# A change to a kernel

A Trainium2 kernel in raw Bass. Each change is traced through the code before it is run; then its result is given, and at the end why.

## The inputs

From the reference program:

~~~python
D_MODEL = 1024
BATCH = 1
SEQ = 512
DEPTH = 1
HEAD_DIM = 64
D_MIX = D_MODEL
A_HEADS = D_MIX // 2 // HEAD_DIM
A_KV = A_HEADS // 4
B_HEADS = D_MIX // 2 // HEAD_DIM
B_KV = B_HEADS // 4
D_A = A_HEADS * HEAD_DIM
D_B = B_HEADS * HEAD_DIM
KV_A = A_KV * HEAD_DIM
KV_B = B_KV * HEAD_DIM
N_HEADS_TOTAL = A_HEADS + B_HEADS
SWA_WINDOW = 128
ATTN_BLOCK = 128
CMP_LEN = 32
CMP_STRIDE = 16
CMP_HIDDEN = 256
SEL_LEN = 64
SEL_TOPK = 16
NSA_WINDOW = 512
NSA_Q_CHUNK = 32
N_NSA_BRANCHES = 3
N_BUCKETS = 32
MAX_DISTANCE = 128
FORCE_BONUS = 1e4
EPS = 1e-6
PROJ_SIZES = (D_A, KV_A, KV_A, D_A,
              D_B, KV_B, KV_B, KV_B, KV_B, KV_B, KV_B, D_B, B_HEADS * N_NSA_BRANCHES)
D_PROJ = sum(PROJ_SIZES)
CONV_WIDTH = D_MODEL
CONV_K = 3
RET_HEADS = 4
RET_QK_DIM = D_MODEL // RET_HEADS
RET_V_DIM = 2 * RET_QK_DIM
RET_QK = RET_HEADS * RET_QK_DIM
RET_V = RET_HEADS * RET_V_DIM
CHUNK = 128
ROPE_BASE = 10000.0
D_FF = -(-8 * D_MODEL // (3 * 256)) * 256
def setup_inputs(seed=0):
    out = dict(first_inputs(seed))
    for name, value in second_inputs(seed + 1).items():
        if name != "x":
            out[name + "_2"] = value
    return out
def setup_inputs(seed=0):
    import zlib
    import numpy as np
    out = dict(_drawn_inputs(seed))
    spreads = {}
    factors = {'b_ada': 8.0,
     'norm_gain': 3.95,
     'b_nsa_gate': 8.0,
     'q_gain_a': 8.0,
     'k_gain_a': 8.0,
     'sinks': 32.564,
     'q_gain_b': 8.0,
     'k_gain_cmp': 8.0,
     'k_gain_sel': 8.0,
     'k_gain_win': 8.0,
     'cmp_pos_k': 8.0,
     'w_cmp_k1': 3.727,
     'w_cmp_k2': 3.877,
     'rel_bias': 2.795,
     'g_ret_2': 14.527,
     'g_ffn_2': 5.334}
    for name, (base, spread) in spreads.items():
        noise = np.random.default_rng([zlib.crc32(name.encode()), seed]).standard_normal(out[name].shape)
        drawn = base * np.exp(spread * noise) if base else spread * noise
        out[name] = __import__('jax').numpy.asarray(drawn.astype(out[name].dtype))
    for name, factor in factors.items():
        out[name] = (out[name] * factor).astype(out[name].dtype)
    return out
~~~

## The kernel

This version passes the check below. Parts that the changes do not touch are left out, as marked.

~~~python
from contextlib import ExitStack
import numpy as np
import concourse.bass as bass
from concourse import mybir
F32 = mybir.dt.float32
F32R = mybir.dt.float32r
ACT = mybir.ActivationFunctionType
ALU = mybir.AluOpType
AX = mybir.AxisListType.X
P = 128
S = 512
NI = S // P
D = 1024
KT = D // P
SLOTS = 4
AHEAD = 2
HD = 64
# ... lines 18 to 22 left out
RET_HEADS = 4
STRIP = S + (NI - 1) * P
D_FF = 2816
FT = D_FF // P
KC, VC, KA, VA, KS, VS, KW, VW, QA, QB, ZA, ZB = 0, 1, 2, 3, 4, 5, 6, 7, 8, 12, 16, 20
IN_COLS = [1792, 1920, 512, 640, 2048, 2176, 2304, 2432]
Q_COLS = [0, 1280]
Z_COLS = [768, 2560]
GB_COL = 3072
GA_COL, GR_COL = 9216, 10240
# ... lines 33 to 39 stand in the diff
_, O_Z, O_GB, O_WO, O_CONV, O_YA, O_QKV, O_GATE, O_YR, O_O, O_FF, O_DOWN = (
    sum(PHASE_OUTS[:n]) for n in range(len(PHASE_OUTS)))
N_OUTS = sum(PHASE_OUTS)
U_PAIRED = 18
NORM_TILES = [QA, QA + 1, QA + 2, QA + 3, QB, QB + 1, QB + 2, QB + 3, KA, KS, KW]
NORM_GAINS = [0, 0, 0, 0, 1, 1, 1, 1, 2, 4, 5]
NORM_GROUPS = [(0, 4), (4, 8), (8, 11)]
# ... lines 47 to 54 stand in the diff
class Step:
    def __init__(self, s):
        self.group, n = divmod(s, 8)
        self.i, self.branch = divmod(self.group, 3)
        self.j, self.g = divmod(n, 2)
        self.head = 4 * self.g + self.j
# ... lines 61 to 70 left out
class Own:
    def __init__(self, eng, sem):
        self.eng, self.sem, self.base, self.n, self.it, self.per = eng, sem, 0, 0, None, 0
# ... lines 74 to 77 left out
    def wait(self):
        v = self.base + self.n
        self.eng.wait_ge(self.sem, v if self.it is None else self.it * self.per + v)
    def begin(self, it, per, first=0):
        self.base += self.n
        self.n, self.it, self.per = 0, it, per
        self.base -= first * per
        self.first = first
    def end(self, count):
        assert self.n == self.per, (self.n, self.per)
        self.base += self.first * self.per + count * self.per
        self.n, self.it = 0, None
def at(it, per, base):
    return base if it is None else it * per + base
def hybrid_block(nc, x, c, w_ada, b_ada, norm_gain, w_in, b_nsa_gate, q_gain_a, k_gain_a, sinks,
# ... lines 93 to 98 left out
    with ExitStack() as stack:
        KB = 1024
        BASE = 16512
        def sb(name, shape, kb, dt=F32):
            return nc.alloc_sbuf_tensor_at(name, shape, dt, offset=BASE + int(kb * KB))
        def sem(name):
            return stack.enter_context(nc.semaphore(name))
        raw = sb("w_raw", [P, SLOTS, KT, P], 0)
        whi = sb("w_hi", [P, SLOTS, KT, P], 16, F32R)
        wlo = sb("w_lo", [P, SLOTS, KT, P], 32, F32R)
# ... lines 109 to 114 left out
        col = const("columns", [P, N_VEC])
# ... lines 116 to 129 left out
        msq = const("mean_squares", [P, NI])
        rstd = const("rstd", [P, NI])
# ... lines 132 to 146 left out
        lg = const("log_decay", [P, 8])
# ... lines 148 to 156 left out
        R = 60
# ... lines 158 to 191 left out
        g_hi = sb("g_hi", [P, KT, S], R, F32R)
        g_lo = sb("g_lo", [P, KT, S], R + 16, F32R)
# ... lines 194 to 198 left out
        tt = sb("temps", [P, 5, S], R + 88)
        a_hi = sb("a_hi", [P, KT, S], R + 99, F32R)
        a_lo = sb("a_lo", [P, KT, S], R + 115, F32R)
        ret = sb("ret", [P, 16, S], R + 48)
        ret_hi = sb("ret_hi", [P, 16, S], R + 48, F32R)
# ... lines 204 to 211 stand in the diff
        k_hi = sb("k_hi", [P, 2, S], R + 107, F32R)
        k_lo = sb("k_lo", [P, 2, S], R + 111, F32R)
        v_hi = sb("v_hi", [P, NI, S], R + 115, F32R)
# ... lines 215 to 221 stand in the diff
        head_sum = sb("head_sum", [P, S], R + 88)
        head_sq = sb("head_sq", [P, 2, S], R + 90)
        head_ssq = sb("head_ssq", [P, S], R + 94)
        val = sb("ret_val", [P, S], R + 96)
        val2 = sb("ret_val2", [P, S], 56)
        val3 = sb("ret_val3", [P, S], 58)
        sig_r = sb("sigmoid_r", [P, KT, S], R + 131)
# ... lines 229 to 241 left out
        ps = nc.alloc_psum_tensor("ps", [P, 8, S], F32)
        raw_in = [sem(f"raw_in{s}") for s in range(SLOTS)]
        raw_in2 = [sem(f"raw_in2_{s}") for s in range(SLOTS)]
        hi_done, lo_done = sem("hi_done"), sem("lo_done")
        unit_done = sem("unit_done")
        evac = sem("evac")
# ... lines 248 to 264 left out
        def pe_unit(pe, it, per, u, per_o, o, mov_hi, mov_lo, kts=KT, k0=0, first=True, last=True,
                    hi_sem=None, lo_sem=None, base=0):
            slot, bank = u % SLOTS, ps[:, o % 4]
            pe.wait_ge(hi_done, at(it, per, u + 1))
            pe.wait_ge(lo_done, at(it, per, u + 1))
            if first and o >= 4:
                pe.wait_ge(evac, at(it, per_o, o - 3))
            passes = ((whi, mov_hi, hi_sem), (wlo, mov_hi, None), (whi, mov_lo, lo_sem))
            for n, (w, mov, ready) in enumerate(passes):
                for k in range(kts):
                    if ready is not None:
                        pe.wait_ge(ready, base + k0 + k + 1)
                    mm = pe.matmul(bank, w[:, slot, k], mov[:, k0 + k],
                                   start=first and n == 0 and k == 0,
                                   stop=last and n == 2 and k == kts - 1)
            mm.then_inc(unit_done, 1)
        def act_convert(act, it, per, u, kts=KT):
            slot = u % SLOTS
            act.wait_ge(raw_in[slot], at(it, 4 * per, 16 * (u // SLOTS + 1)))
            if u < U_PAIRED:
                act.wait_ge(raw_in2[slot], at(it, 4 * per, 16 * (u // SLOTS + 1)))
            if u >= SLOTS:
                act.wait_ge(unit_done, at(it, per, u - 3))
            act.activation(whi[:, slot, 0:kts], raw[:, slot, 0:kts], ACT.Copy).then_inc(hi_done, 1)
        def dve_convert(dve, it, per, u, kts=KT):
            slot = u % SLOTS
            dve.wait_ge(hi_done, at(it, per, u + 1))
            nc.vector.tensor_tensor(wlo[:, slot, 0:kts], raw[:, slot, 0:kts], whi[:, slot, 0:kts].bitcast(F32),
                                    ALU.subtract).then_inc(lo_done, 1)
        def act_out(act, it, per, u, dst, o, func, scale=1.0):
            count = at(it, per, u + 1)
            apart(act, it)
            act.wait_ge(unit_done, count)
            act.activation(dst, ps[:, o % 4], func, scale=scale).then_inc(evac, 1)
# ... lines 299 to 304 stand in the diff
            return t[:, bass.ds(it * per + n, 1)].rearrange("p a n -> p (a n)")
        def col_of(t, it, per, n):
            return t[:, n:n + 1] if it is None else t[:, bass.ds(it * per + n, 1)]
        w_in_v = w_in[0].rearrange("(k p) n -> p k n", p=P)
        w_out_v = w_out[0].rearrange("(k p) n -> p k n", p=P)
        w_in2_v = w_in_2[0].rearrange("(k p) n -> p k n", p=P)
# ... lines 311 to 319 left out
        def _(sp):
            for first, src in ((V_C, c), (V_ADA, b_ada), (V_NORM, norm_gain)):
                n = src.shape[1] // P
                sp.dma_start(vec[first:first + n, :], src.rearrange("a (m p) -> (a m) p", p=P)).then_inc(m["vec_in"], 16)
            sp.dma_start(x_tok[:], x[0].rearrange("(i p) d -> p i d", p=P)).then_inc(m["x_in"], 16)
            for k in range(KT):
                sp.dma_start(ada[:, k], w_ada_v[:, k, 0:2048]).then_inc(ada_in[k // 2], 16)
            def load(it, per, u, src, kts=KT):
                slot = u % SLOTS
                if u >= SLOTS:
                    converted = at(it, per, u - 3)
                    apart(sp, it)
                    sp.wait_ge(hi_done, converted)
                    sp.wait_ge(lo_done, converted)
                sp.dma_start(raw[:, slot, 0:kts], src).then_inc(raw_in[slot], 16)
            def load_pair(u, dst, dst2, src, src2):
                if u >= SLOTS:
                    sp.wait_ge(hi_done, u - 3)
# ... lines 338 to 343 stand in the diff
            for u in range(4):
                load_halves(u, IN_COLS[u])
            sp.wait_ge(m["line_out"], 16)
            sp.wait_ge(m["far_done"], 1)
            for k in range(0, KT, 4):
                sp.dma_start(ada_g[:, k:k + 4], w_ada_v[:, k:k + 4, 2048:3072]).then_inc(m["adag_in"], 16)
# ... lines 350 to 363 left out
            def wide(n):
                return bass.ds(n, P)
            with sp.Fori(0, 2) as it:
                for k in range(4):
                    load(it, 4, U_WO + k, w_out_v[:, :, wide(it * 512 + k * P)])
            with sp.Fori(0, 2) as it:
                for t in range(4):
                    for n, off in enumerate((0, 2048, 1024)):
                        load(it, 12, U_CONV + 3 * t + n, w_in2_v[:, :, wide(it * 512 + off + t * P)])
            with sp.Fori(0, 4) as it:
# ... lines 374 to 394 stand in the diff
                    load(it, 8, U_YR + k, w_yr_v[:, 8 * half:8 * half + 8, wide(it * 512 + (k // 2) * P)])
            with sp.Fori(0, 2) as it:
                for k in range(4):
                    load(it, 4, U_O + k, w_o_v[:, :, wide(it * 512 + k * P)])
            with sp.Fori(0, FT // 2) as it:
                for t in range(2):
                    load(it, 4, U_FF + 2 * t, w_g_v[:, :, wide(it * 256 + t * P)])
                    load(it, 4, U_FF + 2 * t + 1, w_u_v[:, :, wide(it * 256 + t * P)])
# ... lines 403 to 407 left out
            for n, i in enumerate(FIN_ORDER):
                sp.wait_ge(m["fin_a"], n + 1)
                sp.wait_ge(m["fin_d"], n + 1)
                sp.dma_start(out[0].rearrange("(i p) d -> p i d", p=P)[:, i], out_tok[:, i]).then_inc(m["out_done"], 16)
            sp.wait_ge(m["out_done"], 16 * NI)
        @block.gpsimd
        def _(pool):
# ... lines 415 to 426 left out
            own(g.affine_select(out=half_sel[:, 0:1], in_=half_sel[:, 0:1], compare_op=ALU.is_ge, fill=0.0,
                                base=HD - 1, pattern=[[0, 1]], channel_multiplier=-1))
            own(g.affine_select(out=half_sel[:, 1:2], in_=half_sel[:, 1:2], compare_op=ALU.is_ge, fill=0.0,
                                base=-HD, pattern=[[0, 1]], channel_multiplier=1))
# ... lines 431 to 455 left out
            def rsqrt(dst, src, n, parts=P):
                return g.tensor_tensor(dst, src, minus_half[0:parts, :].to_broadcast([parts, n]), ALU.pow)
# ... lines 458 to 468 left out
            for n, (w, t) in enumerate(((w_cmp_k1, KC), (w_cmp_v1, VC))):
# ... lines 470 to 472 left out
                pool.wait_ge(evac, t + 1)
# ... lines 474 to 479 left out
            for n, (a, b) in enumerate(NORM_GROUPS):
                if n == 1:
                    pool.wait_ge(m["kms_done"], 1)
                    rsqrt(kc_rs[0:NC_PAD, :], kc_ms[0:NC_PAD, :], 2, NC_PAD).then_inc(m["krs_done"], 1)
                pool.wait_ge(m["hms_done"], n + 1)
                rsqrt(rstd_h[:, 8 * a:8 * b], msq_h[:, 8 * a:8 * b], 8 * (b - a)).then_inc(m["hrs_done"], 1)
            def norm_rs(q):
                pool.wait_ge(nrm["ms_done"], q + 1)
                rsqrt(rstd[:], msq[:], NI).then_inc(nrm["rs_done"], 1)
            norm_rs(0)
            pool.dma_start(cos_t[:], rope_cos).then_inc(m["tab_in"], 16)
            pool.dma_start(sin_t[:], rope_sin).then_inc(m["tab_in"], 16)
            pool.wait_ge(nrm["t_done"], KT)
            pool.dma_start(x1_dram, x_t[:]).then_inc(m["spill_done"], 16)
            pool.wait_ge(m["al_done"], 8)
            g.iota(delta[:], [[1, STRIP]], base=-(NI - 1) * P, channel_multiplier=-1,
# ... lines 496 to 522 stand in the diff
            norm_rs(2)
        @block.scalar
        def _(act):
            a = nc.scalar
            act.wait_ge(m["col_done"], 1)
            a.activation(csilu[:], col[:, V_C:V_C + 8], ACT.Silu).then_inc(m["csilu_done"], 1)
            for h in range(16):
                act.wait_ge(m["line_mm"], h + 1)
                a.activation(line[:, h], ps[:, 4 + h % 3, 0:LINE], ACT.Copy).then_inc(m["line_ev"], 1)
            act.wait_ge(m["line_ev"], 16)
            a.activation(line_far[:], line[:, 8:16, 0:1].rearrange("p h n -> p (h n)"), ACT.Copy).then_inc(m["far_done"], 1)
            act.wait_ge(m["x_in"], 16)
            for i in range(NI):
                if i:
                    act.wait_ge(m["sumsq_done"], i)
                a.activation(sqx[:], x_tok[:, i], ACT.Square, accum_out=sumsq[:, i:i + 1]).then_inc(m["sumsq_done"], 1)
            for k in range(KT):
                act.wait_ge(m["x_tr"], k + 1)
                a.activation(x_t[:, k], ps[:, k % 4], ACT.Copy).then_inc(m["x_ev"], 1)
# ... lines 542 to 633 left out
            def out_and_square(it, per, u, per_o, o, q, t, scale):
                act_out(act, it, per, u, t[:, o % 2], o, ACT.Copy, scale)
                count = at(it, per_o, q * KT + o - NORM_O[q] + 1)
                apart(act, it)
                act.wait_ge(nrm["x_done"], count)
                a.activation(t[:, 2 + o % 2], tile_of(x_t, it, per_o, o - NORM_O[q]), ACT.Square).then_inc(nrm["xsq_done"], 1)
            def round_norm(q, dst, t):
                for k in range(KT):
                    act.wait_ge(nrm["t_done"], q * KT + k + 1)
                    a.activation(dst[:, k], t[:, k], ACT.Copy).then_inc(nrm["h_done"], 1)
# ... lines 644 to 650 left out
            with act.Fori(0, 2) as it:
                for t in range(4):
# ... lines 653 to 655 left out
                    count = at(it, 4, t + 1)
                    apart(act, it)
                    act.wait_ge(m["af_done"], count)
                    a.activation(tile_of(a_hi, it, 4, t), tt[:, t % 2], ACT.Copy).then_inc(m["ah_done"], 1)
            with act.Fori(0, 4) as it:
                for t in range(2):
                    act_convert(act, it, 4, U_YA + 2 * t + AHEAD)
                    act_out(act, it, 4, U_YA + 2 * t, tt[:, t], O_YA + 2 * t, ACT.Sigmoid)
# ... lines 664 to 723 stand in the diff
                    if k % 2:
                        act_out(act, it, 8, U_YR + k, yr_t[:, (k // 2) % 2], O_YR + k // 2, ACT.Copy)
                        count = at(it, 4, k // 2 + 1)
                        apart(act, it)
                        act.wait_ge(m["mg_done"], count)
                        a.activation(tile_of(m_hi, it, 4, k // 2), mg_t[:], ACT.Copy).then_inc(m["mh_done"], 1)
            with act.Fori(0, 2) as it:
# ... lines 731 to 734 left out
            with act.Fori(0, FT // 2) as it:
                for t in range(2):
# ... lines 737 to 740 left out
                    count = at(it, 2, t + 1)
                    apart(act, it)
                    act.wait_ge(m["prod_done"], count)
                    a.activation(tile_of(act_hi, it, 2, t), tt[:, 4], ACT.Copy).then_inc(m["fh_done"], 1)
# ... lines 745 to 755 left out
        def _(dve):
# ... lines 757 to 825 left out
            def cmp_input(n):
# ... lines 827 to 832 left out
                for half in range(2):
                    src = bass.AP(shifted[:].tensor, shifted[:, half, 0:1].offset,
# ... lines 835 to 935 left out
            for s in range(STEPS):
# ... lines 937 to 961 left out
                if G >= 0 and part in (2, 3, 4):
# ... lines 963 to 974 left out
                    elif part == 3:
# ... lines 976 to 982 left out
                        dst = o_tmp if branch else oa
# ... lines 984 to 1063 left out
            with dve.Fori(0, 2) as it:
                own.begin(it, 16)
                for t in range(4):
# ... lines 1067 to 1082 left out
                    dve.wait_ge(evac, at(it, 12, O_CONV + 3 * t + 3))
# ... lines 1084 to 1086 left out
                    v.tensor_tensor(tile_of(a_lo, it, 4, t), tt[:, t % 2], tile_of(a_hi, it, 4, t).bitcast(F32),
                                    ALU.subtract).then_inc(m["al_done"], 1)
                    dve.wait_ge(m["al_done"], at(it, 4, t + 1))
                own.end(2)
            with dve.Fori(0, 4) as it:
                own.begin(it, 2)
                for t in range(2):
                    dve_convert(dve, it, 4, U_YA + 2 * t + AHEAD)
                    dve_convert(dve, it, 4, U_YA + 2 * t + 1 + AHEAD)
                    dve.wait_ge(evac, at(it, 4, O_YA + 2 * t + 2))
                    own(v.tensor_tensor(tile_of(ya, it, 2, t), tt[:, t], tt[:, 2 + t], ALU.mult))
                own.end(4)
# ... lines 1099 to 1112 stand in the diff
                            own(ins)
                        else:
# ... lines 1115 to 1198 stand in the diff
                    dve_convert(dve, it, 8, U_YR + k + AHEAD)
                    if k % 2:
                        t = k // 2
                        dve.wait_ge(evac, at(it, 4, O_YR + t + 1))
                        own(v.tensor_tensor(yr_t[:, t % 2], yr_t[:, t % 2], tile_of(sig_r, it, 4, t), ALU.mult))
                        own.wait()
                        v.tensor_tensor(mg_t[:], yr_t[:, t % 2], tile_of(ya, it, 4, t), ALU.add).then_inc(m["mg_done"], 1)
                        dve.wait_ge(m["mh_done"], at(it, 4, t + 1))
                        v.tensor_tensor(tile_of(m_lo, it, 4, t), mg_t[:], tile_of(m_hi, it, 4, t).bitcast(F32),
                                        ALU.subtract).then_inc(m["ml_done"], 1)
# ... lines 1209 to 1217 left out
            with dve.Fori(0, FT // 2) as it:
                for t in range(2):
                    dve_convert(dve, it, 4, U_FF + 2 * t + AHEAD)
                    dve_convert(dve, it, 4, U_FF + 2 * t + 1 + AHEAD)
                    dve.wait_ge(evac, at(it, 4, O_FF + 2 * t + 2))
# ... lines 1223 to 1241 left out
        def _(pe):
            def trans(dst, src, parts=P):
                return pe.transpose(dst, src, ident[0:parts, 0:parts])
            def blk(i):
                return slice(i * P, (i + 1) * P)
            def row_on_half(g, bank, cols, src, parts=P):
                wide = src.to_broadcast([parts, HD])
# ... lines 1249 to 1442 left out
            with pe.Fori(0, 2) as it:
                for k in range(4):
                    pe_unit(pe, it, 4, U_WO + k, 4, O_WO + k, y_hi, y_lo)
            norm(0, tt)
            with pe.Fori(0, 2) as it:
                for k in range(12):
                    pe_unit(pe, it, 12, U_CONV + k, 12, O_CONV + k, g_hi, g_lo,
                            hi_sem=nrm["h_done"] if k == 0 else None, lo_sem=nrm["l_done"] if k == 0 else None)
            with pe.Fori(0, 4) as it:
                for t in range(2):
# ... lines 1453 to 1503 stand in the diff
                    half = k % 2
                    pe_unit(pe, it, 8, U_YR + k, 4, O_YR + k // 2, ret_hi, ret_lo, k0=8 * half, first=half == 0,
                            last=half == 1, hi_sem=m["rh_done"] if k < 2 else None, lo_sem=m["rl_done"] if k < 2 else None)
            with pe.Fori(0, 2) as it:
                for k in range(4):
                    pe_unit(pe, it, 4, U_O + k, 4, O_O + k, m_hi, m_lo,
                            hi_sem=m["mh_done"] if k == 0 else None, lo_sem=m["ml_done"] if k == 0 else None)
            norm(1, tt_o)
            with pe.Fori(0, FT // 2) as it:
                for k in range(4):
                    pe_unit(pe, it, 4, U_FF + k, 4, O_FF + k, f_hi, f_lo,
                            hi_sem=nrm["h_done"] if k == 0 else None, lo_sem=nrm["l_done"] if k == 0 else None,
                            base=KT)
# ... lines 1517 to 1578 left out
~~~

## The check

Each version is built for the chip and then run in the instruction-level simulator with its race detector on. The run must end, and the outputs must be finite and agree with the reference within bounds. A version can fail by a data race, a semaphore race, a deadlock, NaN or inf, wrong values, a read of memory that it has not written, or a refusal by the build. The simulator fills memory that was never written with NaN and refuses most reads of bytes that still belong to an earlier tile.

## Change 1, to the kernel above

~~~diff
--- before.py
+++ after.py
@@ -33,7 +33,7 @@
 V_C, V_ADA, V_NORM, V_CONV, V_RET, V_MIX, V_FFN, V_FIN, V_GAIN = 0, 8, 32, 40, 64, 80, 88, 96, 104
 N_VEC = 110
 VEC_DMAS, VEC2_DMAS = 3, 19
-PHASE_OUTS = (16, 8, 1, KT, 3 * KT, 2 * KT, 8 * RET_HEADS, 16 + KT, KT, KT, 2 * FT, KT)
+PHASE_OUTS = (16, 8, 1, KT, 3 * KT, 2 * KT, 4 * RET_HEADS, 16 + KT, KT, KT, 2 * FT, KT)
 PHASE_UNITS = (16, 8, 1, KT, 3 * KT, 2 * KT, 8 * RET_HEADS, 16 + KT, 2 * KT, KT, 2 * FT, 3 * KT)
 _, U_Z, U_GB, U_WO, U_CONV, U_YA, U_QKV, U_GATE, U_YR, U_O, U_FF, U_DOWN = (
     sum(PHASE_UNITS[:n]) for n in range(len(PHASE_UNITS)))
@@ -47,8 +47,7 @@
 BCAST_AT = {18: (0, 1), 19: (2, 3), 20: (4, 5), 21: (6, 7), 22: (8, 9), 23: (10,)}
 NORM_O = [O_WO, O_O, O_DOWN]
 FIN_ORDER = (1, 2, 3, 0)
-RS_BANK = [4, 5, (O_QKV + 4) % 4, (O_QKV + 5) % 4]
-PV_BANK = [5, 6, 7, 4]
+RS_BANK = [(O_QKV + j) % 4 for j in range(4)]
 N_GROUPS = 3 * NI
 N_ATT = 8 * N_GROUPS
 STEPS = N_ATT + 9
@@ -204,8 +203,8 @@
         ret_lo = sb("ret_lo", [P, 16, S], R + 99, F32R)
         strip = sb("strip", [P, STRIP], R + 80)
         delta = sb("delta", [P, STRIP], R + 83.5)
-        strip2 = sb("strip2", [P, STRIP], R + 87)
-        v_t = sb("v_t", [P, 2, S], R + 91)
+        strip2 = sb("strip2", [P, STRIP], R + 107)
+        q_raw = sb("q_raw", [P, 2, S], R + 91)
         p_f = sb("p_f", [P, 2, S], R + 95)
         q_hi = sb("q_hi", [P, 2, S], R + 99, F32R)
         q_lo = sb("q_lo", [P, 2, S], R + 103, F32R)
@@ -215,7 +214,7 @@
         v_lo = sb("v_lo", [P, NI, S], R + 123, F32R)
         p_hi = sb("p_hi", [P, NI, S], R + 131, F32R)
         p_lo = sb("p_lo", [P, NI, S], R + 139, F32R)
-        qk_raw = sb("qk_raw", [P, 4, S], R + 131)
+        k_raw = sb("k_raw", [P, 2, S], R + 131)
         rot_t = sb("rot_t", [P, 2, S], R + 139)
         rot_o = sb("rot_o", [P, 2, S], R + 143)
         sg = sb("silu_g", [P, 4, S], R + 80)
@@ -299,6 +298,8 @@
         def apart(eng, it):
             if it is not None:
                 eng.wait_ge(hi_done, 1)
+        def half_rows(t, u):
+            return t[:, u % SLOTS].rearrange("p k n -> p (k n)").rearrange("p (a n) -> p a n", a=2)
         def tile_of(t, it, per, n):
             if it is None:
                 return t[:, n]
@@ -338,6 +339,10 @@
                     sp.wait_ge(lo_done, u - 3)
                 sp.dma_start(dst, src).then_inc(raw_in[u % SLOTS], 16)
                 sp.dma_start(dst2, src2).then_inc(raw_in2[u % SLOTS], 16)
+            def load_rows(u, src):
+                sp.wait_ge(hi_done, u - 3)
+                sp.wait_ge(lo_done, u - 3)
+                sp.dma_start(half_rows(raw, u), src).then_inc(raw_in[u % SLOTS], 16)
             def load_halves(u, cut):
                 r, w = raw[:, u % SLOTS], w_in_v[:, :, cut:cut + P]
                 load_pair(u, r[:, 0:4], r[:, 4:8], w[:, 0:4], w[:, 4:8])
@@ -374,21 +379,16 @@
                 for t in range(2):
                     load(it, 4, U_YA + 2 * t, w_in2_v[:, :, wide(it * 256 + GA_COL + t * P)])
                     load(it, 4, U_YA + 2 * t + 1, w_ya_v[:, :, wide((it * 2 + t) * P)])
-            with sp.Fori(0, 4) as it:
-                for k in range(8):
-                    if k < 4:
-                        cut = it * 256 + (3072 + 1024 * (k // 2) + (k % 2) * P)
-                    else:
-                        cut = it * 512 + (5120 + (k - 4) * P)
-                    load(it, 8, U_QKV + k, w_in2_v[:, :, wide(cut)])
-            with sp.Fori(0, 2) as it:
-                for k in range(12):
-                    h, n = divmod(k, 6)
-                    if n >= 2:
-                        cut = it * 1024 + (7168 + h * 512 + (n - 2) * P)
-                    else:
-                        cut = it * 512 + (GR_COL + h * 256 + n * P)
-                    load(it, 12, U_GATE + k, w_in2_v[:, :, wide(cut)])
+            for h in range(RET_HEADS):
+                for k in range(4):
+                    cut = h * 256 + 3072 + 1024 * (k // 2) + (k % 2) * P
+                    load(None, 0, U_QKV + 8 * h + k, w_in2_v[:, :, cut:cut + P])
+                for c2 in range(4):
+                    load_rows(U_QKV + 8 * h + 4 + c2, w_in2_v[:, 2 * c2:2 * c2 + 2, 5120 + 512 * h:5632 + 512 * h])
+            for h in range(RET_HEADS):
+                for n in range(6):
+                    cut = 7168 + h * 512 + n * P if n < 4 else GR_COL + h * 256 + (n - 4) * P
+                    load(None, 0, U_GATE + 6 * h + n, w_in2_v[:, :, cut:cut + P])
             with sp.Fori(0, 2) as it:
                 for k in range(8):
                     half = k % 2
@@ -496,27 +496,25 @@
                    allow_small_or_imprecise_dtypes=True).then_inc(m["delta_done"], 1)
             pool.wait_ge(m["spill_done"], 16)
             hown = Own(pool, m["pool_own2"])
-            pool.wait_ge(m["ret_ev"], 16)
-            with pool.Fori(0, 2) as it:
-                hown.begin(it, 6)
-                for hh in range(2):
-                    r = [tile_of(ret, it, 8, 4 * hh + t) for t in range(4)]
-                    hown(g.tensor_tensor(head_sum[:], r[0], r[1], ALU.add))
-                    hown.wait()
-                    hown(g.tensor_tensor(head_sum[:], head_sum[:], r[2], ALU.add))
-                    hown.wait()
-                    g.tensor_tensor(head_sum[:], head_sum[:], r[3], ALU.add).then_inc(m["hsum_done"], 1)
-                    pool.wait_ge(m["hsq_done"], at(it, 8, 4 * hh + 2))
-                    g.tensor_tensor(head_ssq[:], head_sq[:, 0], head_sq[:, 1], ALU.add).then_inc(m["hpair_done"], 1)
-                    pool.wait_ge(m["hpair_done"], at(it, 2, hh + 1))
-                    pool.wait_ge(m["hsq_done"], at(it, 8, 4 * hh + 3))
-                    hown(g.tensor_tensor(head_ssq[:], head_ssq[:], head_sq[:, 0], ALU.add))
-                    hown.wait()
-                    pool.wait_ge(m["hsq_done"], at(it, 8, 4 * hh + 4))
-                    g.tensor_tensor(head_ssq[:], head_ssq[:], head_sq[:, 1], ALU.add).then_inc(m["hssq_done"], 1)
-                    pool.wait_ge(m["rms2_done"], at(it, 2, hh + 1))
-                    rsqrt(rstd[:], msq[:], NI).then_inc(m["rrs_done"], 1)
-            hown.end(2)
+            for h in range(RET_HEADS):
+                pool.wait_ge(m["ret_ev"], 4 * h + 4)
+                if h:
+                    pool.wait_ge(m["mu_mm"], h)
+                hown(g.tensor_tensor(head_sum[:], ret[:, 4 * h], ret[:, 4 * h + 1], ALU.add))
+                hown.wait()
+                hown(g.tensor_tensor(head_sum[:], head_sum[:], ret[:, 4 * h + 2], ALU.add))
+                hown.wait()
+                g.tensor_tensor(head_sum[:], head_sum[:], ret[:, 4 * h + 3], ALU.add).then_inc(m["hsum_done"], 1)
+                pool.wait_ge(m["hsq_done"], 4 * h + 2)
+                g.tensor_tensor(head_ssq[:], head_sq[:, 0], head_sq[:, 1], ALU.add).then_inc(m["hpair_done"], 1)
+                pool.wait_ge(m["hpair_done"], h + 1)
+                pool.wait_ge(m["hsq_done"], 4 * h + 3)
+                hown(g.tensor_tensor(head_ssq[:], head_ssq[:], head_sq[:, 0], ALU.add))
+                hown.wait()
+                pool.wait_ge(m["hsq_done"], 4 * h + 4)
+                g.tensor_tensor(head_ssq[:], head_ssq[:], head_sq[:, 1], ALU.add).then_inc(m["hssq_done"], 1)
+                pool.wait_ge(m["rms2_done"], h + 1)
+                rsqrt(rstd[:], msq[:], NI).then_inc(m["rrs_done"], 1)
             pool.wait_ge(m["rl_done"], 16)
             pool.dma_start(x1_back[:], x1_dram).then_inc(m["back_in"], 16)
             norm_rs(1)
@@ -664,60 +662,56 @@
                     act_convert(act, it, 4, U_YA + 2 * t + 1 + AHEAD)
                     act_out(act, it, 4, U_YA + 2 * t + 1, tt[:, 2 + t], O_YA + 2 * t + 1, ACT.Copy)
             act.wait_ge(m["spill_done"], 16)
-            with act.Fori(0, RET_HEADS) as it:
-                def p_round(j):
-                    act.wait_ge(m["pm_done"], at(it, 4, j + 1))
-                    a.activation(p_hi[:, j], p_f[:, j % 2], ACT.Copy).then_inc(m["ph_done"], 1)
-                def v_round(t):
-                    act.wait_ge(m["vtr_mm"], at(it, 4, t + 1))
-                    a.activation(v_hi[:, :, t * P:(t + 1) * P],
-                                 ps[:, 4 + t].rearrange("p (j e) -> p j e", j=NI), ACT.Copy).then_inc(m["vh_done"], 1)
+            def ret_out(h):
+                for t in range(4):
+                    act.wait_ge(m["rpv_mm"], 4 * h + t + 1)
+                    a.activation(ret[:, 4 * h + t], ps[:, 4 + t], ACT.Copy).then_inc(m["ret_ev"], 1)
+            for h in range(RET_HEADS):
                 for k in range(8):
-                    act_convert(act, it, 8, U_QKV + k + AHEAD)
-                    dst = qk_raw[:, k] if k < 4 else v_t[:, k % 2]
-                    act_out(act, it, 8, U_QKV + k, dst, O_QKV + k, ACT.Copy)
+                    u = U_QKV + 8 * h + k
+                    act_convert(act, None, 0, u + AHEAD)
+                    if k == 0 and h == 0:
+                        act.wait_ge(lo_done, u + AHEAD + 1)
+                    if k < 4:
+                        act_out(act, None, 0, u, (q_raw if k < 2 else k_raw)[:, k % 2], O_QKV + 4 * h + k, ACT.Copy)
+                    if k == 0 and h:
+                        ret_out(h - 1)
                     if k == 1:
-                        act.wait_ge(m["strip_done"], at(it, 1, 1))
+                        act.wait_ge(m["strip_done"], h + 1)
                         a.activation(strip[:], strip[:], ACT.Exp).then_inc(m["decay_done"], 1)
                     if k in (3, 5):
                         dst = q_hi if k == 3 else k_hi
-                        act.wait_ge(m["rot_done"], at(it, 2, (k - 1) // 2))
+                        act.wait_ge(m["rot_done"], 2 * h + (k - 1) // 2)
                         for t in range(2):
                             a.activation(dst[:, t], rot_o[:, t], ACT.Copy).then_inc(m["qkh_done"], 1)
-                    if k >= 5:
-                        v_round(k - 5)
-                for j in range(3):
-                    p_round(j)
-                v_round(3)
-                p_round(3)
-                for t in range(4):
-                    count = at(it, 4, t + 1)
-                    apart(act, it)
-                    act.wait_ge(m["rpv_mm"], count)
-                    a.activation(tile_of(ret, it, 4, t), ps[:, PV_BANK[t]], ACT.Copy).then_inc(m["ret_ev"], 1)
-            with act.Fori(0, 2) as it:
-                for k in range(12):
-                    hh, n = divmod(k, 6)
-                    act_convert(act, it, 12, U_GATE + k + AHEAD)
-                    if n >= 2:
-                        act_out(act, it, 12, U_GATE + k, sg[:, n - 2], O_GATE + k, ACT.Silu)
+                    if k == 6:
+                        for j in range(4):
+                            act.wait_ge(m["pm_done"], 4 * h + j + 1)
+                            a.activation(p_hi[:, j], p_f[:, j % 2], ACT.Copy).then_inc(m["ph_done"], 1)
+                    if k == 7:
+                        act.wait_ge(unit_done, u + 1)
+                        for j in range(NI):
+                            a.activation(v_hi[:, j], ps[:, 4 + j], ACT.Copy).then_inc(m["vh_done"], 1)
+            for h in range(RET_HEADS):
+                for n in range(6):
+                    u, o = U_GATE + 6 * h + n, O_GATE + 6 * h + n
+                    act_convert(act, None, 0, u + AHEAD)
+                    if n < 4:
+                        act_out(act, None, 0, u, sg[:, n], o, ACT.Silu)
                     else:
-                        act_out(act, it, 12, U_GATE + k, tile_of(sig_r, it, 4, 2 * hh + n), O_GATE + k, ACT.Sigmoid)
+                        act_out(act, None, 0, u, sig_r[:, 2 * h + n - 4], o, ACT.Sigmoid)
+                    if n == 0 and h == 0:
+                        ret_out(RET_HEADS - 1)
                     if n == 1:
                         for t in range(4):
-                            act.wait_ge(m["sub_done"], at(it, 8, 4 * hh + t + 1))
+                            act.wait_ge(m["sub_done"], 4 * h + t + 1)
                             if t >= 2:
-                                count = at(it, 2, hh + 1)
-                                apart(act, it)
-                                act.wait_ge(m["hpair_done"], count)
-                            a.activation(head_sq[:, t % 2], tile_of(ret, it, 8, 4 * hh + t), ACT.Square).then_inc(m["hsq_done"], 1)
+                                act.wait_ge(m["hpair_done"], h + 1)
+                            a.activation(head_sq[:, t % 2], ret[:, 4 * h + t], ACT.Square).then_inc(m["hsq_done"], 1)
                     if n == 5:
                         for t in range(4):
-                            count = at(it, 8, 4 * hh + t + 1)
-                            apart(act, it)
-                            act.wait_ge(m["val_done"], count)
-                            a.activation(tile_of(ret_hi, it, 8, 4 * hh + t), (val2, val3)[t % 2][:],
-                                         ACT.Copy).then_inc(m["rh_done"], 1)
+                            act.wait_ge(m["val_done"], 4 * h + t + 1)
+                            a.activation(ret_hi[:, 4 * h + t], (val2, val3)[t % 2][:], ACT.Copy).then_inc(m["rh_done"], 1)
             with act.Fori(0, 2) as it:
                 for k in range(8):
                     act_convert(act, it, 8, U_YR + k + AHEAD)
@@ -1099,14 +1093,13 @@
             dve.wait_ge(m["delta_done"], 1)
             dve.wait_ge(m["tab_in"], 32)
             own.wait()
-            with dve.Fori(0, RET_HEADS) as it:
-                own.begin(it, 12)
-                def rotate(r):
+            for h in range(RET_HEADS):
+                def rotate(x):
                     for n, (x0, x1, op) in enumerate(((cos_t, sin_t, ALU.subtract), (sin_t, cos_t, ALU.add))):
                         if n:
                             own.wait()
-                        own(v.tensor_tensor(rot_t[:, 0], qk_raw[:, r], x0[:], ALU.mult))
-                        own(v.tensor_tensor(rot_t[:, 1], qk_raw[:, r + 1], x1[:], ALU.mult))
+                        own(v.tensor_tensor(rot_t[:, 0], x[:, 0], x0[:], ALU.mult))
+                        own(v.tensor_tensor(rot_t[:, 1], x[:, 1], x1[:], ALU.mult))
                         own.wait()
                         ins = v.tensor_tensor(rot_o[:, n], rot_t[:, 0], rot_t[:, 1], op)
                         if n == 0:
@@ -1115,84 +1108,82 @@
                             ins.then_inc(m["rot_done"], 1)
                 def rest(hi, lo, base):
                     for t in range(2):
-                        dve.wait_ge(m["qkh_done"], at(it, 4, base + t + 1))
+                        dve.wait_ge(m["qkh_done"], 4 * h + base + t + 1)
                         v.tensor_tensor(lo[:, t], rot_o[:, t], hi[:, t].bitcast(F32), ALU.subtract).then_inc(m["qkl_done"], 1)
-                def v_rest(t):
-                    dve.wait_ge(m["vh_done"], at(it, 4, t + 1))
-                    cut = slice(t * P, (t + 1) * P)
-                    v.tensor_tensor(v_lo[:, :, cut], ps[:, 4 + t].rearrange("p (j e) -> p j e", j=NI),
-                                    v_hi[:, :, cut].bitcast(F32), ALU.subtract).then_inc(m["vl_done"], 1)
                 def p_mult(j):
                     if j >= 2:
-                        dve.wait_ge(m["pl_done"], at(it, 4, j - 1))
-                    dve.wait_ge(m["rs_mm"], at(it, 4, j + 1))
+                        dve.wait_ge(m["pl_done"], 4 * h + j - 1)
+                    dve.wait_ge(m["rs_mm"], 4 * h + j + 1)
                     cut = (NI - 1 - j) * P
                     v.scalar_tensor_tensor(out=p_f[:, j % 2], in0=ps[:, RS_BANK[j]], scalar=0.0625,
                                            in1=strip[:, cut:cut + S], op0=ALU.mult, op1=ALU.mult).then_inc(m["pm_done"], 1)
                 def p_rest(j):
-                    dve.wait_ge(m["ph_done"], at(it, 4, j + 1))
+                    dve.wait_ge(m["ph_done"], 4 * h + j + 1)
                     v.tensor_tensor(p_lo[:, j], p_f[:, j % 2], p_hi[:, j].bitcast(F32), ALU.subtract).then_inc(m["pl_done"], 1)
                 for k in range(8):
-                    dve_convert(dve, it, 8, U_QKV + k + AHEAD)
+                    dve_convert(dve, None, 0, U_QKV + 8 * h + k + AHEAD)
                     if k == 0:
-                        own(v.tensor_scalar(strip[:], delta[:], 0.0, col_of(lg, it, 1, 0), ALU.max, ALU.mult))
-                        own(v.tensor_scalar(strip2[:], delta[:], 0.0, col_of(lg, it, 1, 4), ALU.min, ALU.mult))
+                        if h == 0:
+                            dve.wait_ge(unit_done, U_QKV)
+                        own(v.tensor_scalar(strip[:], delta[:], 0.0, lg[:, h:h + 1], ALU.max, ALU.mult))
+                        own(v.tensor_scalar(strip2[:], delta[:], 0.0, lg[:, 4 + h:5 + h], ALU.min, ALU.mult))
                         own.wait()
                         v.tensor_tensor(strip[:], strip[:], strip2[:], ALU.add).then_inc(m["strip_done"], 1)
-                    if k in (2, 4):
-                        dve.wait_ge(evac, at(it, 8, O_QKV + k))
-                        rotate(k - 2)
+                    if k == 2:
+                        dve.wait_ge(evac, O_QKV + 4 * h + 2)
+                        rotate(q_raw)
                     if k == 3:
                         rest(q_hi, q_lo, 0)
+                    if k == 4:
+                        dve.wait_ge(evac, O_QKV + 4 * h + 4)
+                        rotate(k_raw)
                     if k == 5:
                         rest(k_hi, k_lo, 2)
-                    if k in (5, 6):
-                        v_rest(k - 5)
-                dve.wait_ge(m["decay_done"], at(it, 1, 1))
-                p_mult(0)
-                p_mult(1)
-                p_rest(0)
-                v_rest(2)
-                p_mult(2)
-                p_rest(1)
-                v_rest(3)
-                p_mult(3)
-                p_rest(2)
-                p_rest(3)
-                own.end(RET_HEADS)
-            with dve.Fori(0, 2) as it:
-                own.begin(it, 8)
-                for k in range(12):
-                    hh, n = divmod(k, 6)
-                    dve_convert(dve, it, 12, U_GATE + k + AHEAD)
+                    if k == 6:
+                        dve.wait_ge(m["decay_done"], h + 1)
+                        p_mult(0)
+                        p_mult(1)
+                        p_rest(0)
+                        p_mult(2)
+                        p_rest(1)
+                        p_mult(3)
+                        p_rest(2)
+                        p_rest(3)
+                    if k == 7:
+                        for j in range(NI):
+                            dve.wait_ge(m["vh_done"], 4 * h + j + 1)
+                            v.tensor_tensor(v_lo[:, j], ps[:, 4 + j], v_hi[:, j].bitcast(F32),
+                                            ALU.subtract).then_inc(m["vl_done"], 1)
+            for h in range(RET_HEADS):
+                for n in range(6):
+                    dve_convert(dve, None, 0, U_GATE + 6 * h + n + AHEAD)
                     if n == 1:
-                        dve.wait_ge(m["mu_mm"], at(it, 2, hh + 1))
+                        dve.wait_ge(m["mu_mm"], h + 1)
                         for t in range(4):
-                            r = tile_of(ret, it, 8, 4 * hh + t)
+                            r = ret[:, 4 * h + t]
                             v.tensor_tensor(r, r, ps[:, 4], ALU.subtract).then_inc(m["sub_done"], 1)
                     if n == 4:
-                        dve.wait_ge(m["rst_mm"], at(it, 2, hh + 1))
+                        dve.wait_ge(m["rst_mm"], h + 1)
                         v.tensor_scalar(msq[:], ps[:, 5, 0:NI], 1.0 / 512, EPS, ALU.mult, ALU.add).then_inc(m["rms2_done"], 1)
                     if n == 5:
-                        dve.wait_ge(m["rbc_mm"], at(it, 2, hh + 1))
-                        dve.wait_ge(evac, at(it, 12, O_GATE + 6 * hh + 6))
+                        dve.wait_ge(m["rbc_mm"], h + 1)
+                        dve.wait_ge(evac, O_GATE + 6 * h + 6)
                         def ret_rest(t):
-                            dve.wait_ge(m["rh_done"], at(it, 8, 4 * hh + t + 1))
-                            v.tensor_tensor(tile_of(ret_lo, it, 8, 4 * hh + t), (val2, val3)[t % 2][:],
-                                            tile_of(ret_hi, it, 8, 4 * hh + t).bitcast(F32), ALU.subtract).then_inc(m["rl_done"], 1)
+                            dve.wait_ge(m["rh_done"], 4 * h + t + 1)
+                            v.tensor_tensor(ret_lo[:, 4 * h + t], (val2, val3)[t % 2][:],
+                                            ret_hi[:, 4 * h + t].bitcast(F32), ALU.subtract).then_inc(m["rl_done"], 1)
                         for t in range(4):
-                            own(v.scalar_tensor_tensor(out=val[:], in0=tile_of(ret, it, 8, 4 * hh + t),
-                                                       scalar=col_of(col, it, 8, V_RET + 4 * hh + t), in1=ps[:, 6],
-                                                       op0=ALU.mult, op1=ALU.mult))
+                            c1 = V_RET + 4 * h + t
+                            own(v.scalar_tensor_tensor(out=val[:], in0=ret[:, 4 * h + t], scalar=col[:, c1:c1 + 1],
+                                                       in1=ps[:, 6], op0=ALU.mult, op1=ALU.mult))
                             own.wait()
                             if t >= 2:
-                                dve.wait_ge(m["rl_done"], at(it, 8, 4 * hh + t - 1))
+                                dve.wait_ge(m["rl_done"], 4 * h + t - 1)
                             v.tensor_tensor((val2, val3)[t % 2][:], val[:], sg[:, t], ALU.mult).then_inc(m["val_done"], 1)
                             if t:
                                 ret_rest(t - 1)
-                            dve.wait_ge(m["val_done"], at(it, 8, 4 * hh + t + 1))
+                            dve.wait_ge(m["val_done"], 4 * h + t + 1)
                         ret_rest(3)
-                own.end(2)
             with dve.Fori(0, 2) as it:
                 own.begin(it, 4)
                 for k in range(8):
@@ -1453,51 +1444,65 @@
                     pe_unit(pe, it, 4, U_YA + 2 * t, 4, O_YA + 2 * t, g_hi, g_lo)
                     pe_unit(pe, it, 4, U_YA + 2 * t + 1, 4, O_YA + 2 * t + 1, a_hi, a_lo,
                             hi_sem=m["ah_done"] if t == 0 else None, lo_sem=m["al_done"] if t == 0 else None)
-            with pe.Fori(0, RET_HEADS) as it:
-                def v_trans(t):
-                    pe.wait_ge(evac, at(it, 8, O_QKV + 5 + t))
-                    for j in range(NI):
-                        mm = trans(ps[:, 4 + t, blk(j)], v_t[:, t % 2, blk(j)])
-                    mm.then_inc(m["vtr_mm"], 1)
-                def scores(j):
+            def v_unit(h, c2):
+                u = U_QKV + 8 * h + 4 + c2
+                pe.wait_ge(hi_done, u + 1)
+                pe.wait_ge(lo_done, u + 1)
+                if h and c2 == 0:
+                    pe.wait_ge(m["ret_ev"], 4 * h)
+                for j in range(NI):
+                    for n, (x, w) in enumerate(((g_hi, whi), (g_hi, wlo), (g_lo, whi))):
+                        for kk in range(2):
+                            mm = pe.matmul(ps[:, 4 + j], x[:, 2 * c2 + kk, blk(j)], half_rows(w, u)[:, kk],
+                                           start=c2 == 0 and n == 0 and kk == 0, stop=c2 == 3 and n == 2 and kk == 1)
+                mm.then_inc(unit_done, 1)
+            def scores(h):
+                pe.wait_ge(m["qkl_done"], 4 * h + 4)
+                for j in range(4):
                     for n, (k, q) in enumerate(((k_hi, q_hi), (k_lo, q_hi), (k_hi, q_lo))):
                         for t in range(2):
                             mm = pe.matmul(ps[:, RS_BANK[j]], k[:, t, blk(j)], q[:, t], start=n == 0 and t == 0,
                                            stop=n == 2 and t == 1)
                     mm.then_inc(m["rs_mm"], 1)
-                for k in range(8):
-                    pe_unit(pe, it, 8, U_QKV + k, 8, O_QKV + k, g_hi, g_lo)
-                    if k >= 5:
-                        v_trans(k - 5)
-                pe.wait_ge(m["qkl_done"], at(it, 4, 4))
-                for j in range(4):
-                    if j < 2:
-                        pe.wait_ge(m["vl_done"], at(it, 4, j + 1))
-                    scores(j)
-                v_trans(3)
-                pe.wait_ge(m["pm_done"], at(it, 4, 2))
+            def read_out(h):
                 for t in range(4):
-                    if t in (1, 2):
-                        pe.wait_ge(m["vl_done"], at(it, 4, t + 2))
                     for n, (w, p) in enumerate(((v_hi, p_hi), (v_lo, p_hi), (v_hi, p_lo))):
                         for j in range(NI):
-                            if t == 0 and n != 1:
-                                pe.wait_ge(m["ph_done" if n == 0 else "pl_done"], at(it, 4, j + 1))
-                            mm = pe.matmul(ps[:, PV_BANK[t]], w[:, j, blk(t)], p[:, j], start=n == 0 and j == 0,
+                            if t == 0:
+                                pe.wait_ge(m[("ph_done", "vl_done", "pl_done")[n]], 4 * h + j + 1)
+                                if n == 0:
+                                    pe.wait_ge(m["vl_done"], 4 * h + 1)
+                                    pe.wait_ge(m["vh_done"], 4 * h + j + 1)
+                            mm = pe.matmul(ps[:, 4 + t], w[:, j, blk(t)], p[:, j], start=n == 0 and j == 0,
                                            stop=n == 2 and j == NI - 1)
                     mm.then_inc(m["rpv_mm"], 1)
-            with pe.Fori(0, 2) as it:
-                for k in range(12):
-                    hh, n = divmod(k, 6)
-                    pe_unit(pe, it, 12, U_GATE + k, 12, O_GATE + k, g_hi, g_lo)
+            for h in range(RET_HEADS):
+                for k in range(4):
+                    if h:
+                        pe.wait_ge(m["pm_done"], 4 * h - 3 + k)
+                    pe_unit(pe, None, 0, U_QKV + 8 * h + k, 0, O_QKV + 4 * h + k, g_hi, g_lo)
+                    if k == 0 and h:
+                        read_out(h - 1)
+                for c2 in range(3):
+                    v_unit(h, c2)
+                scores(h)
+                v_unit(h, 3)
+            for h in range(RET_HEADS):
+                for n in range(6):
+                    if h == 0 and n < 4:
+                        pe.wait_ge(m["pm_done"], 4 * RET_HEADS - 3 + n)
+                    pe_unit(pe, None, 0, U_GATE + 6 * h + n, 0, O_GATE + 6 * h + n, g_hi, g_lo)
+                    if h == 0 and n == 0:
+                        read_out(RET_HEADS - 1)
+                        pe.wait_ge(m["ret_ev"], 4 * RET_HEADS)
                     if n == 0:
-                        pe.wait_ge(m["hsum_done"], at(it, 2, hh + 1))
+                        pe.wait_ge(m["hsum_done"], h + 1)
                         pe.matmul(ps[:, 4], mean512[:], head_sum[:], start=True, stop=True).then_inc(m["mu_mm"], 1)
                     if n == 3:
-                        pe.wait_ge(m["hssq_done"], at(it, 2, hh + 1))
+                        pe.wait_ge(m["hssq_done"], h + 1)
                         column_sums(5, head_ssq, NI).then_inc(m["rst_mm"], 1)
                     if n == 5:
-                        pe.wait_ge(m["rrs_done"], at(it, 2, hh + 1))
+                        pe.wait_ge(m["rrs_done"], h + 1)
                         rows_bc(6).then_inc(m["rbc_mm"], 1)
             with pe.Fori(0, 2) as it:
                 for k in range(8):
~~~

### Trace

1. Hunks, in order.
- `PHASE_OUTS`: QKV falls from 32 outputs to 16. O_QKV=73, O_GATE=89, O_YR=113. U_QKV=73, U_GATE=105 and U_YR=129 stay.
- `RS_BANK` becomes banks 1,2,3,0; `PV_BANK` goes, so the read-out uses banks 4 to 7.
- `strip2` moves to R+107; `q_raw` sits at R+91; `k_raw` replaces `qk_raw` at R+131.
- `half_rows` views a weight slot as [P,2,512]; `load_rows` fills it.
- SP: QKV and gate loads unrolled, gate order now four silu tiles and then two sigmoid tiles.
- Pool: head sums unrolled and started per head.
- ACT, DVE, PE: unrolled; v is computed token-major without transposes; each read-out is deferred into the next head.

2. Shapes and columns. A slot holds KT*P = 1024 floats, and [2,512] is the same 1024. The source `w_in2_v[:, 2 * c2:2 * c2 + 2, 5120 + 512 * h:5632 + 512 * h]` is [128,2,512]. For c2=3 it takes k tiles 6 and 7, and `v_unit` pairs them with `x[:, 2 * c2 + kk, blk(j)]`. The output is [128 tokens, 512], exactly one 2 KiB bank, which is the Trainium skill's PSUM limit for one matmul. `v_hi[:, j]` has tokens in partitions and v columns in the row, which is what `read_out` slices by `blk(t)`. Gate tiles: h=3, n=5 reads GR_COL+896 and lands in `sig_r[:, 7]`. All consistent.

3. Unit and output counts. One 16 per `load_rows` matches `act_convert`'s `16 * (u // SLOTS + 1)`, since u ≥ U_PAIRED takes no second semaphore. `v_unit` increments `unit_done` once, so 8 per head. ACT increments `evac` only for k<4, four per head: 73+16=89=O_GATE. Gate adds 24, giving 113=O_YR. The later loops have per_o 4, and O_YR mod 4 is 1 as it was with 129. The bank rotation holds.

4. Does `v_unit` accumulation survive the matmuls between? Each j has its own bank 4+j; `start` falls only at c2=0, n=0, kk=0. `scores(h)` between c2=2 and c2=3 writes banks 1,2,3,0 only. The Trainium skill says that a first matmul clears only its own bank, so no partial sum is lost.

5. Banks 0 to 3. Scores for j write bank (1+j)%4, the bank of output k=j. PE first waits `qkl_done` 4h+4; DVE reaches that only after `evac` O_QKV+4h+4, so all four outputs are evacuated. The next head's unit k waits `pm_done` 4h-3+k: h=1,k=0 waits 1, h=3,k=3 waits 12. Each is the p_mult that reads that bank. Gate h=0 waits 13 to 16 for n=0 to 3. Closed.

6. Banks 4 to 7. ACT reads v after `unit_done` u+1 for offset 7; DVE follows one bank behind through `vh_done`. May `read_out` overwrite a bank still being read? At t=0 it waits `vl_done` 4h+1 before writing bank 4, and n=1 waits up to 4h+4 before t=1 writes bank 5. `v_unit(h,0)` waits `ret_ev` 4h. Gate head 0 waits `ret_ev` 16 before `mu_mm` writes bank 4. No two engines meet on a bank.

7. `strip2` at R+107 to 110.5 now lies inside `k_hi` (R+107 to 111) and on the earlier `a_hi` (R+99 to 115). At h=0 DVE waits `unit_done` U_QKV, so every YA matmul has finished with `a_hi`. At h=1, does the strip2 write meet scores(0) reading `k_hi`? DVE has passed p_mult(3), which waited `rs_mm` 4, the last scores matmul; and PE issued those only after all `qkl_done`, which covers DVE's own reads of `k_hi`. In the other direction ACT writes `k_hi` at k=5 after `strip_done`, waited at k=1, the add that read strip2. Both ways ordered.

8. `q_raw` at R+91 to 95 covers parts of `tt` (R+88 to 98), which DVE reads in the last `ya` products. ACT writes q_raw at h=0, k=0. The line `act.wait_ge(lo_done, u + AHEAD + 1)` asks for 76, the conversion of unit 75. DVE issues it after `own.wait()`, whose count includes all eight `ya` products. Is that a circle? That conversion needs `hi_done` 76, which ACT has just issued, and older loads, evacuations and pool work. No circle. In later heads `rot_done` orders the rewrite.

9. `k_raw` (R+131 to 135), `rot_t` and `rot_o` (R+139 to 147) share bytes with `p_hi` and `p_lo`, which `read_out(h-1)` still reads in head h. ACT writes k_raw at k=2, after `ret_out(h-1)` waited `rpv_mm` 4h at k=0. DVE rotates only after `evac` O_QKV+4h+2, which ACT raises at k=1, also after that wait. Within a head, p_hi is written at k=6 after `rot_done`, and p_lo after the qkh, qkl and `rs_mm` chain. `v_hi`, `v_lo`, `q_hi` and `p_f` follow `rpv_mm` or `pm_done`/`pl_done` the same way: p_mult(0) of head 1 needs scores(1), which PE issues after `read_out(0)` waited `pl_done` 4.

10. Deadlock, trip h=1. PE: unit 81 needs conversions made at ACT/DVE k=6 of head 0; `read_out(0)` needs p and v parts made in k=6 and 7. ACT k=0: converts 83, evacuates, then waits `rpv_mm` 4. DVE k=0 makes the strip, k=1 waits ACT's conversion. PE `v_unit(1,0..2)` needs conversions from k=2,3,4 and `ret_ev` 4. Scores need `qkl_done`, made at k=5 from rotations at k=2 and 4. ACT k=6 converts before waiting `pm_done`; its conversion needs only the first v unit. DVE k=6 then gets `rs_mm`. `v_unit(1,3)` uses a conversion from k=5. ACT k=7 waits it. The p chain mult 0, 1, rest 0, mult 2 matches ACT's order 0 to 3. The chain advances; the gate serves head 3 by `read_out(3)` and `ret_out(3)` in its first trip.

11. Pool now writes `head_sum` (R+88 to 90) after `ret_ev` 4, during head 1. Who else holds those bytes? The old strip2 (R+87 to 90.5) would have; it has moved. `tt[:, 0]` is finished. q_raw starts at R+91. So the early sum is clear. Pool then waits `hsq_done` 2 until the gate. `head_sum` reuse waits `mu_mm` h. `head_sq` and `head_ssq` over q_raw/p_f come after `sub_done`, hence after read_out(3) with `pl_done` 16.

12. Gate reuse. `sg` (R+80 to 88) covers strip and delta; ACT has waited `pm_done` 16 before it. Next head's sg[0] follows all four `val_done` waits at n=5. `sig_r` on p_hi/p_lo is written at n=4, after `rpv_mm` 16. `ret_lo` over q, k and v follows `mu_mm`, which PE issues after read_out(3). Sums, `rst_mm`, `rrs_done` and `rbc_mm` form one chain per head, and bank 6 is rewritten only after the next head's `rms2_done`, past the earlier `val_done`.

13. Own counters: with `it` None, `wait` uses base+n, and the later `own.begin` adds n. DVE still does 12 per head and then 4 per head. The definitions of the `m` semaphores are left out; the printed names that remain in use all appear in the old lines too.

14. Nothing unordered, unwritten or circular was found. The riskiest new access is strip2 over k_hi, closed by `dve.wait_ge(m["rs_mm"], 4 * h + j + 1)`, and over a_hi by `dve.wait_ge(unit_done, U_QKV)`. The forecast is a pass; the remaining doubt is an overlap with a buffer in the left-out allocations.

Verdict before the run: it passes the check (chance of passing: 86 in 100).

### Result

The version passed the check. It also gave the right result on a Trainium2 chip.

## Why change 1 passed

A near version failed with a data race:

~~~text
RaceCondition: Single-core race (core 0)
WRITE(head_sum_158) without proper synchronization with prior op READ(strip2_143) which is DVE instruction #651, but this WRITE is only synchronized with DVE instructions through #647.
Prior Instruction I-4495 : DVE TensorTensor wait:S[dve_own]>=160 out=[dt.float32@strip_141_set:[[896, 128], [1, 896]]] in=[dt.float32@strip_141_set:[[896, 128], [1, 896]], dt.float32@strip2_143_set:[[896, 128], [1, 896]]] op=AluOpType.add  update:S[strip_done]++1
[cut]
~~~

From that version to this one:

~~~diff
--- before.py
+++ after.py
@@ -204,5 +204,5 @@
         strip = sb("strip", [P, STRIP], R + 80)
         delta = sb("delta", [P, STRIP], R + 83.5)
-        strip2 = sb("strip2", [P, STRIP], R + 87)
+        strip2 = sb("strip2", [P, STRIP], R + 107)
         q_raw = sb("q_raw", [P, 2, S], R + 91)
         p_f = sb("p_f", [P, 2, S], R + 95)
@@ -388,5 +388,5 @@
             for h in range(RET_HEADS):
                 for n in range(6):
-                    cut = 7168 + h * 512 + (n - 2) * P if n >= 2 else GR_COL + h * 256 + n * P
+                    cut = 7168 + h * 512 + n * P if n < 4 else GR_COL + h * 256 + (n - 4) * P
                     load(None, 0, U_GATE + 6 * h + n, w_in2_v[:, :, cut:cut + P])
             with sp.Fori(0, 2) as it:
@@ -697,8 +697,8 @@
                     u, o = U_GATE + 6 * h + n, O_GATE + 6 * h + n
                     act_convert(act, None, 0, u + AHEAD)
-                    if n >= 2:
-                        act_out(act, None, 0, u, sg[:, n - 2], o, ACT.Silu)
+                    if n < 4:
+                        act_out(act, None, 0, u, sg[:, n], o, ACT.Silu)
                     else:
-                        act_out(act, None, 0, u, sig_r[:, 2 * h + n], o, ACT.Sigmoid)
+                        act_out(act, None, 0, u, sig_r[:, 2 * h + n - 4], o, ACT.Sigmoid)
                     if n == 0 and h == 0:
                         ret_out(RET_HEADS - 1)
@@ -1124,4 +1124,6 @@
                     dve_convert(dve, None, 0, U_QKV + 8 * h + k + AHEAD)
                     if k == 0:
+                        if h == 0:
+                            dve.wait_ge(unit_done, U_QKV)
                         own(v.tensor_scalar(strip[:], delta[:], 0.0, lg[:, h:h + 1], ALU.max, ALU.mult))
                         own(v.tensor_scalar(strip2[:], delta[:], 0.0, lg[:, 4 + h:5 + h], ALU.min, ALU.mult))
~~~

The riskiest new access is Pool's first head sum. `head_sum` takes R+88 to R+90. Before the change `strip2` held R+87 to R+90.5, protected by `pool.wait_ge(m["ret_ev"], 16)`: no sum began until all four heads were read out. Now Pool waits only `4 * h + 4`, so head 0's sum starts once `ret_out(0)` finishes during head 1, with nothing ordering it after head 1's `strip2` read.

The near version kept the old address, and its message names that pair: a write of `head_sum` against a DVE add reading `strip2`, #651, synchronized only through #647. Likely #647 is head 0's last `v_lo` subtract, which `read_out(0)` awaits through `vl_done`; one conversion and three strip operations then reach #651. The rule, from the message, is that a write to shared bytes must be synchronized with their prior reader.

`strip2 = sb("strip2", [P, STRIP], R + 107)` removes the overlap. The new bytes lie in `a_hi` and `k_hi`. `dve.wait_ge(unit_done, U_QKV)`, 73, puts head 0's write after the YA matmuls. Later, `rs_mm` in `p_mult(3)` puts it after the scores that read `k_hi`, and ACT's `strip_done` wait precedes the next `k_hi` write.

The trace in hindsight. The forecast was right. Step 11 decided it, by naming old `strip2` as the holder of the `head_sum` bytes, the pair in the near version's message; step 7 closed the new address. Recounted: 73, 89 and 113 outputs, banks 1, 2, 3, 0, 12 DVE own counts per head, then 4. Step 13 leaves the `m` definitions unseen, and step 14 leaves overlaps with left-out buffers open; the pass settles both for the simulator, and the separate chip run gave the right result.

To carry over. When a change starts one engine's work a head earlier, list every buffer sharing bytes with what it writes, and check that the new, smaller wait still covers their last readers. If a buffer is moved to clear an overlap, repeat the check at its new address.
